# A change to a kernel

A Trainium2 kernel in raw Bass. Each change is traced through the code before it is run; then its result is given, and at the end why.

## The inputs

From the reference program:

~~~python
D_MODEL = 1024
BATCH = 1
SEQ = 256
DEPTH = 2
HEAD_DIM = 64
D_MIX = D_MODEL
POOL_WIDTH = D_MIX // 4
POOL_WINDOWS = (2, 4, 8, 16)
POOL_GROUP = POOL_WIDTH // len(POOL_WINDOWS)
MOBA_WIDTH = D_MIX // 4
MOBA_HEADS = MOBA_WIDTH // HEAD_DIM
MOBA_BLOCK = 256
MOBA_TOPK = 3
MOBA_QCHUNK = 32
DIL_WIDTH = D_MIX // 4
DIL_HEADS = DIL_WIDTH // HEAD_DIM
DILATIONS = ((128, 1), (512, 4), (2048, 16))
CONV_WIDTH = D_MIX - POOL_WIDTH - MOBA_WIDTH - DIL_WIDTH
CONV_KERNEL = 31
ROPE_THETA = 500000.0
ROPE_DIMS = HEAD_DIM // 4
D_FF = 2816
RMS_EPS = 1e-6
LN_EPS = 1e-5
NEG_INF = -1e30
OFF_POOL = 0
OFF_MOBA = OFF_POOL + POOL_WIDTH
OFF_DIL = OFF_MOBA + 3 * MOBA_WIDTH
OFF_CONV = OFF_DIL + 3 * DIL_WIDTH
D_IN = OFF_CONV + 2 * CONV_WIDTH
GRID_W = 64
CTX_LEN = 256
EPS = 1e-6
NEG_INF_2 = -1e30
MIX_WIDTH = D_MODEL
A_GROUPS = 4
A_CHUNK = 128
A_WIDTH = MIX_WIDTH // 2
A_GDIM = A_WIDTH // A_GROUPS
B_HEADS = 8
B_WIDTH = MIX_WIDTH - A_WIDTH
B_HDIM = B_WIDTH // B_HEADS
def setup_inputs(seed=0):
    out = dict(first_inputs(seed))
    for name, value in second_inputs(seed + 1).items():
        if name != "x":
            out[name + "_2"] = value
    return out
def setup_inputs(seed=0):
    import zlib
    import numpy as np
    out = dict(_drawn_inputs(seed))
    spreads = {}
    factors = {'conv_b': 6.396,
     'conv_ln_b': 8.0,
     'a_b_s_2': 3.235,
     'a_v_g_2': 5.624,
     'b_rpb_2': 6.343,
     'c_q_g_2': 8.0,
     'c_k_g_2': 8.0,
     'conv_b_2': 5.417}
    for name, (base, spread) in spreads.items():
        noise = np.random.default_rng([zlib.crc32(name.encode()), seed]).standard_normal(out[name].shape)
        drawn = base * np.exp(spread * noise) if base else spread * noise
        out[name] = __import__('jax').numpy.asarray(drawn.astype(out[name].dtype))
    for name, factor in factors.items():
        out[name] = (out[name] * factor).astype(out[name].dtype)
    return out
~~~

## The kernel

This version passes the check below. Parts that the changes do not touch are left out, as marked.

~~~python
from contextlib import ExitStack
import numpy as np
import concourse.bass as bass
from concourse import mybir
F = mybir.dt.float32
R = mybir.dt.float32r
I32 = mybir.dt.int32
ACT = mybir.ActivationFunctionType
ALU = mybir.AluOpType
AX = mybir.AxisListType.X
MUL, ADD, SUB = ALU.mult, ALU.add, ALU.subtract
DEPTH = 2
# ... lines 13 to 15 left out
C_ALL = {"ident": 128, "mean1024": 128, "mean256": 128, "headcols": 2, "rope1": 128, "rope2": 128, "invf": 1, "pick": 2}
# ... lines 17 to 21 left out
def columns(names):
# ... lines 23 to 30 left out
    def tick(self, key):
        self.count += self.step
        self.also(key)
        return self.sem, self.step
# ... lines 35 to 39 left out
class Counting:
    def any(self, *args, **kw):
        return self
# ... lines 43 to 50 stand in the diff
        for f in ("ffn1", "ffn2"):
            for j in range(11):
                out += [(f"{f}_gate", 11 * l + j), (f"{f}_up", 11 * l + j)]
            out += [(f"{f}_down", 11 * l + j) for j in range(11)]
            if f == "ffn1":
# ... lines 56 to 68 left out
def program(nc, a, out):
    with ExitStack() as ctx:
# ... lines 71 to 75 left out
        X = sb("X", [128, 2, 8, 256])
        xx = sb("xx", [128, 2, 8, 512], R)
        xh, xl = xx[:, 0, :, :], xx[:, 1, :, :]
        big = sb("big", [128, 11264])
        hh = sb("hh", [128, 2, 512], R)
        hl = sb("hl", [128, 2, 512], R)
        tmp = sb("tmp", [128, 6, 512])
# ... lines 83 to 93 left out
        pick = sb("pick", [128, 24])
# ... lines 95 to 98 left out
        ps = [ctx.enter_context(nc.psum_tensor(f"ps{i}", [128, 512], F)) for i in range(8)]
        signals = []
        def signal(name, step=1):
            signals.append(Signal(ctx.enter_context(nc.semaphore("s_" + name)), step))
            return signals[-1]
        vec_in, ca_in, pos_in = (signal(n, 16) for n in ("vec_in", "ca_in", "pos_in"))
        norm_in, x_in = signal("norm_in", 16), [signal(f"x_in{i}", 16) for i in range(2)]
        first_raw = [signal(f"first_raw{i}", 16) for i in range(2)]
        cb_in, ctx_in, out_done = (signal(n, 16) for n in ("cb_in", "ctx_in", "out_done"))
        raw_in = [signal(f"raw_in{i}", 16) for i in range(SLOTS)]
        ada_in = [signal(f"ada_in{i}", 16) for i in range(2)]
        bias_in = [signal(f"bias_in{i}", 16) for i in range(4)]
        product = signal("product")
        w_high, x_high, squared, rooted = (signal(n) for n in ("w_high", "x_high", "squared", "rooted"))
        gated, copied, exped, turned = (signal(n) for n in ("gated", "copied", "exped", "turned"))
        half, shifted, gain_row, table = (signal(n) for n in ("half", "shifted", "gain_row", "table"))
        evened = signal("evened")
        w_low, x_low, summed, scaled = (signal(n) for n in ("w_low", "x_low", "summed", "scaled"))
        normed, hidden, resid, tapped = (signal(n) for n in ("normed", "hidden", "resid", "tapped"))
        added, picked = signal("added"), signal("picked")
        roped, masked, row_max, divided = (signal(n) for n in ("roped", "masked", "row_max", "divided"))
# ... lines 120 to 125 stand in the diff
        def one(name):
            i, n = c1_at[name]
            return cb[:, i:i + n]
# ... lines 129 to 131 left out
        def v(name, k=0, n=1):
            i = v_at[name][0] + k
            return vec[:, i:i + n]
# ... lines 135 to 138 left out
        def both(t):
            return t.unsqueeze(1).to_broadcast([128, 2, 256])
        def T(i):
            return tmp[:, i, :]
        def mcol(l, c, k, s):
            return mod[:, l, 8 * c + k, s:s + 1]
        def stream(b, s):
            return X[:, s, 2 * b:2 * b + 2, :]
# ... lines 147 to 180 left out
        Xs = [by_token(X[:, q, :, :].rearrange("p k n -> p (k n)")) for q in range(2)]
        Ys = [by_token(big[:, 2048 * q:2048 * q + 2048]) for q in range(2)]
# ... lines 183 to 188 left out
        def piece_in(prev, b):
            return resid[prev, b if prev[0] != "mix" else b // 2 * 2 + 1]
        before = {("mix", 0): ("ffn1", 0), ("ffn2", 0): ("mix", 0), ("ffn1", 1): ("ffn2", 0), ("mix", 1): ("ffn1", 1),
                  ("ffn2", 1): ("mix", 1), ("final", 0, 0): ("ffn2", 1)}
        def gain(s, k):
            return v({"mix": "mix_norm"}.get(s[0], s[0] + "_norm"), 8 * s[1] + k)
        def ada_buf(f):
            return big[:, 5632 + 2048 * (f % 2):7680 + 2048 * (f % 2)]
        hc = big[:, 0:572].rearrange("p (c t) -> p c t", t=286)
        yc = big[:, 572:1084].rearrange("p (c t) -> p c t", t=256)
        qk = {n: big[:, 1084 + 512 * i:1596 + 512 * i] for i, n in enumerate(("qd", "kd", "qm", "km"))}
        vs = {n: big[:, 3132 + 512 * i:3644 + 512 * i].rearrange("p (a f) -> p a f", f=256)
              for i, n in enumerate(("vd", "vm"))}
        U = big[:, 9728:10272].rearrange("p (c t) -> p c t", t=272)
# ... lines 203 to 209 stand in the diff
        Ke = big[:, 2048:4096].rearrange("p (c t) -> p c t", t=512)
        Ve = big[:, 4096:6144].rearrange("p (a f) -> p a f", f=512)
        Ue = big[:, 6144:8192].rearrange("p (c t) -> p c t", t=512)
        VA = big[:, 8192:10240].rearrange("p (a f) -> p a f", f=512)
        bias_at = [aux[:, 0, :], aux[:, 1, :], big[:, 10240:10752], big[:, 10752:11264]]
        Qo = big[:, 0:2048].rearrange("p (c t) -> p c t", t=256)
        Ko = big[:, 2048:3072].rearrange("p (c t) -> p c t", t=512)
        Vo = big[:, 3072:4096].rearrange("p (a f) -> p a f", f=256)
        k_places = [big[:, 10240:10752], big[:, 10752:11264], cb[:, 768:1280], cb[:, 1280:1792]]
# ... lines 219 to 226 left out
        gain_diags = {"final": (T(2), T(3)), ("m", 0, 0): (T(0), T(1)), ("m", 0, 1): (big[:, 10240:10752], big[:, 10752:11264]),
# ... lines 228 to 345 left out
        def sync(sp):
# ... lines 347 to 353 left out
            sp.dma_start(X[:, 1, 0:4, :], a["x"][:, 0:4, :]).then_inc(*x_in[0].tick(0))
            sp.dma_start(raw[:, 0, 0:1024], first[:, 0:1024]).then_inc(*first_raw[0].tick(0))
            sp.dma_start(X[:, 1, 4:8, :], a["x"][:, 4:8, :]).then_inc(*x_in[1].tick(0))
# ... lines 357 to 364 left out
            sp.dma_start(ada_buf(0), a["w_ada"][0]).then_inc(*ada_in[0].tick(0))
            load(*order[7:9])
            sp.dma_start(ada_buf(1), a["w_ada"][1]).then_inc(*ada_in[1].tick(1))
# ... lines 368 to 371 left out
            sp.wait_ge(*product[("mix", 1), "out", 3])
            sp.dma_start(cb[:, 0:c2_n], a["c_two"]).then_inc(*cb_in.tick("two"))
            sp.dma_start(X[:, 1, :, :], a["ctx"]).then_inc(*ctx_in.tick(0))
# ... lines 375 to 384 left out
            for p in range(4):
                sp.wait_ge(*resid["out", p])
                sp.dma_start(out[:, 2 * p:2 * p + 2, :], X[:, 1, 2 * p:2 * p + 2, :]).then_inc(*out_done.tick(p))
            sp.wait_ge(*out_done[3])
        def tensor(pe):
# ... lines 390 to 393 left out
            def mm(o, lhsT, rhs, start, stop):
                return pe.matmul(o, lhsT, rhs, start=start, stop=stop, skip_group_check=True)
# ... lines 396 to 445 left out
            def tokens(u, banks, keys, tiles, x_waits=None, together=False, aside={}, last=True, source=None):
# ... lines 447 to 467 left out
                if last:
                    product.also(("unit", u))
            fills = [0]
            def ada_columns(g):
                pe.wait_ge(*half[g])
                pe.wait_ge(*picked[0])
# ... lines 474 to 479 stand in the diff
                fills[0] += 1
                g, i = f // 12, f % 12
                if f == 0:
                    pe.wait_ge(*gated["c"])
                if g and i == 0:
                    ada_columns(g - 1)
                pe.wait_ge(*ada_in[f % 2][f])
# ... lines 487 to 495 stand in the diff
                for t_ in range(2):
                    for h in range(2):
                        at = 256 * h + 128 * t_
                        m = mm(ps[b][:, 2 * t_:2 * t_ + 2], T(t)[:, at:at + 128], const("mean1024")[:, 0:2],
# ... lines 500 to 502 left out
            def spread(key, t, b, after):
                pe.wait_ge(*scaled[key, "diag"])
                claim(b)
                mm(ps[b][:, 0:256], const("mean256"), T(t)[:, 0:256], True, True).then_inc(*product.tick((key, "rs")))
                freed[b] = after
            def conv_down(s, l, streams, aside={}):
                steps = [(j, q) for j in range(9) for q in streams] + [(j, q) for q in streams for j in (9, 10)]
                for n, (j, q) in enumerate(steps):
                    u = unit["w_down", 11 * l + j]
                    pe.wait_ge(*w_low[u])
                    pe.wait_ge(*x_low[s, "h", n])
# ... lines 514 to 533 left out
            def gains(key, banks):
                for h, b in enumerate(banks):
                    claim(b)
                    pe.wait_ge(*gain_diag[key, h])
                    mm(ps[b][:, :], const("mean256"), gain_diags[key][h], True, True).then_inc(
# ... lines 539 to 551 left out
            def ctx_tokens(i):
# ... lines 553 to 557 left out
                m.then_inc(*product.tick(("ctx tokens", i)))
                freed[b] = copied["ctx tokens", i]
            def turn(s, p):
# ... lines 561 to 563 left out
                pe.wait_ge(*resid[prev, p if prev[0] == "mix" else 2 * (p // 2) + 1])
# ... lines 565 to 570 left out
            def to_tokens():
# ... lines 572 to 574 left out
                for b in range(4):
                    for c in range(4):
                        m = pe.transpose(ps[b][:, 128 * c:128 * c + 128],
                                         X[:, 1, 4 * (b // 2) + c, 128 * (b % 2):128 * (b % 2) + 128], const("ident"))
                    m.then_inc(*product.tick(("tokens", b)))
                    freed[b] = copied["tokens", b]
            def roots(s, b):
                spread(s, 4, b, copied[s, "roots"])
            def turns_beside(s):
                if s == ("ffn1", 0):
                    return {8: to_tokens}
                if before[s][0] == "mix":
                    return {8: lambda: turn(s, 3)}
                return {4: lambda: turn(s, 2), 5: lambda: turn(s, 3)}
            def down_tokens(s, name, l, then, aside):
# ... lines 590 to 598 left out
                for n in range(10):
                    pe.wait_ge(*w_low[unit[name, 11 * l + n]])
                    pe.wait_ge(*x_low[s, "h", n])
# ... lines 602 to 607 stand in the diff
                    product.also(("unit", unit[name, 11 * l + n]))
                pe.wait_ge(*w_low[unit[name, 11 * l + 10]])
                pe.wait_ge(*x_low[s, "h", 10])
# ... lines 611 to 619 left out
                product.also(("unit", unit[name, 11 * l + 10]))
            def ffn(tag, l, then, aside={}):
                s = (tag, l)
# ... lines 623 to 629 stand in the diff
                        banks = ffn_banks[(2 * j + i) % 3]
                        halves(unit[f"{tag}_{part}", 11 * l + j], banks, (s, part, j), x_waits if first else None, beside)
                        for c, b in enumerate(banks):
# ... lines 633 to 638 stand in the diff
                    for h, hd in H.pair_of(p):
                        if H.banks2(h) or q == 0:
                            claim(H.bank(h, q))
                        for w in hd["qk_in"]:
                            pe.wait_ge(*w)
                        mm(H.score(h, q), hd["q"](q), hd["k"](hd["W"][q]), True, True).then_inc(
                            *product.tick((H.name, "s", h, q)))
                        freed[H.bank(h, q)] = (masked if hd["mask"] else exped)[H.name, h, q if H.banks2(h) else 1]
            def turns(H, p):
                for h, hd in H.pair_of(p):
                    for q in range(2):
# ... lines 650 to 653 left out
                        for kc in range(hd["W"][q] // 128):
                            m = pe.transpose(ps[b][:, 128 * kc:128 * kc + 128], e[:, 128 * kc:128 * kc + 128],
                                             const("ident"))
# ... lines 657 to 673 left out
            def unit_scores(A, u):
                for j, (q, off, n) in enumerate(A.parts(u)):
                    for i, hd in A.pair_of(u):
# ... lines 677 to 680 left out
                        mm(ps[A.bank(u, i)][:, off:off + n], hd["q"](q), hd["k"], True, True).then_inc(
# ... lines 682 to 717 left out
            def mixer(l):
# ... lines 719 to 725 left out
                def rope(n, t):
# ... lines 727 to 729 left out
                    mm(ps[b][:, :], const("rope1"), T(t), True, True).then_inc(*product.tick((s, "rope", n)))
# ... lines 731 to 792 left out
            def out_proj(l, name, streams, x_waits, aside):
                order_ = [(0, q) for q in streams] + [(j, q) for q in streams for j in (1, 2, 3)]
                for n, (j, q) in enumerate(order_):
                    B = ("m", l, q)
                    tokens(unit[name, j], [n], [(B, "y", j)], (2 * q, 2 * q + 1), x_waits[q] if j == 0 else None, False,
                           aside.get((j, q), {}), last=q == streams[-1])
                    freed[n] = y_out[B, j]
            def even():
# ... lines 801 to 850 left out
                waits = [[[mixed["even", "x", k]] if k < 4 else [x_low["even", "o", 4 * q + k - 4]] for k in range(8)]
# ... lines 852 to 883 left out
            def odd():
# ... lines 885 to 913 left out
                def turn(x, t, b, lo, n):
# ... lines 915 to 917 left out
                    mm(ps[b][:, lo:lo + n], const("rope2"), T(t)[:, 0:n], True, True).then_inc(
# ... lines 919 to 980 left out
            for p in range(4):
                claim(4 + p)
                for t in range(2):
                    for c in range(2):
                        m = pe.transpose(ps[4 + p][:, 256 * c + 128 * t:256 * c + 128 * t + 128],
                                         Xs[0][:, t, 256 * p + 128 * c:256 * p + 128 * c + 128], const("ident"))
                m.then_inc(*product.tick(("out x", p)))
            for p in range(4):
                claim(p)
                pe.wait_ge(*normed["out", p // 2 * 2 + 1])
                for t in range(2):
                    for c in range(2):
                        m = pe.transpose(ps[p][:, 256 * c + 128 * t:256 * c + 128 * t + 128],
                                         Ys[0][:, t, 256 * p + 128 * c:256 * p + 128 * c + 128], const("ident"))
                m.then_inc(*product.tick(("out y", p)))
        def scalar(act):
# ... lines 997 to 1008 left out
                act.activation(tiny[:, 0:1], v("eps6"), f).then_inc(*table.tick(0))
            fills = [0]
            def fill():
# ... lines 1012 to 1020 stand in the diff
                    act.activation(tmp[:, 5, 0:256], ps[7][:, 256:512], ACT.Copy).then_inc(*half.tick(g))
            def root2(key, b, R_, eps):
# ... lines 1023 to 1054 left out
            def enter_first(s):
                act.wait_ge(*norm_in[0])
                for i in range(2):
                    act.wait_ge(*x_in[i][0])
                    for k in range(4 * i, 4 * i + 4):
                        act.activation(xh[:, k, 0:256], X[:, 1, k, :], ACT.Copy, scale=gain(s, k)).then_inc(
                            *x_high.tick((s, k)))
                    high_half(0, i)
                for b in range(4):
                    act.wait_ge(*product["tokens", b])
                    act.activation(piece(b), ps[b][:, :], ACT.Copy).then_inc(*copied.tick(("tokens", b)))
                for i in range(2):
                    high_half(1, i)
                for b in range(4):
                    act.wait_ge(*copied["tokens", b])
                    act.activation(T(b), piece(b), ACT.Square, accum_out=sq[:, b:b + 1]).then_inc(*squared.tick((s, b)))
                root(s)
# ... lines 1072 to 1079 stand in the diff
                if n >= 2:
                    act.wait_ge(*product[s, "h", n - 2])
                act.activation(pair(hh[:, n % 2, :]), hid[:, 2 * j:2 * j + 2, 256 * q:256 * q + 256],
                               ACT.Copy).then_inc(*x_high.tick((s, "h", n)))
            def ffn(tag, l, aside={}, beside_down={}):
                s = (tag, l)
                hid = big[:, 0:NF * 256].rearrange("p (c t) -> p c t", t=256)
                roots(s, 6)
                for j in range(11):
# ... lines 1089 to 1095 left out
                    act.activation(T(j % 2), T(j % 2), ACT.Silu).then_inc(*gated.tick((s, j)))
                    high_after(u)
                    high_after(u + 1)
                    if j in ADA_AT[s]:
# ... lines 1100 to 1169 left out
            def mixer(l):
# ... lines 1171 to 1187 left out
                act.activation(T(4), T(4), ACT.Sigmoid).then_inc(*gated.tick((s, "g")))
# ... lines 1189 to 1237 left out
                for c in range(2):
                    act.wait_ge(*gated[s, "ln", c])
# ... lines 1240 to 1268 left out
            def ctx_squares():
                C = ("pre", 0, 1)
                act.wait_ge(*modulated[0])
# ... lines 1272 to 1278 stand in the diff
                    act.activation(pair(T((3, 4, 5, 4)[b])), stream(b, 1), ACT.Square).then_inc(*squared.tick((C, b)))
            def ctx_root():
# ... lines 1281 to 1283 left out
            def ctx_tokens(i):
                act.wait_ge(*product["ctx tokens", 2 if i < 2 else 3])
                act.activation(half_of(Xs[1], 2 * (i % 2) + i // 2), ps[(4, 5, 6, 4)[i]][:, :], ACT.Copy).then_inc(
                    *copied.tick(("ctx tokens", i)))
# ... lines 1288 to 1407 left out
            def conv_ffn(l, streams, aside, chain):
# ... lines 1409 to 1426 left out
                def silu(j):
                    for c in range(ns):
                        t = conv_tile(ns, 1, j, c)
                        act.wait_ge(*tapped[s, 1, j, c])
                        act.activation(T(t), T(t), ACT.Silu).then_inc(*gated.tick((s, j, c)))
# ... lines 1432 to 1576 left out
            for p in range(4):
                act.wait_ge(*product["out x", p])
                act.activation(X[:, 1, 2 * p:2 * p + 2, :], pair(ps[4 + p][:, :]), ACT.Copy).then_inc(
                    *copied.tick(("out x", p)))
        def vector(dve):
# ... lines 1582 to 1588 left out
            def add_squares(key, b, acc, t):
# ... lines 1590 to 1592 left out
                dve.tensor_tensor(acc, acc, t, ADD).then_inc(*summed.tick((key, b)))
# ... lines 1594 to 1598 left out
                    dve.tensor_scalar(t[:, 128 * t_:128 * t_ + 128], const("ident"), R_[:, 2 + t_:3 + t_], 256.0, MUL,
                                      MUL).then_inc(*scaled.tick((key, "diag")))
            def x_low_parts(s, p):
                for c in range(2):
                    dve.wait_ge(*x_high[s, p])
                    dve.scalar_tensor_tensor(out=xl[:, 2 * p + c, 0:256], in0=ps[p][:, 256 * c:256 * c + 256],
                                             scalar=gain(s, 2 * p + c), in1=f32(xh[:, 2 * p + c, 0:256]), op0=MUL,
                                             op1=SUB).then_inc(*x_low.tick((s, "x", 2 * p + c)))
            def residual(s, b):
                dve.wait_ge(*product[s, "down", b])
                dve.scalar_tensor_tensor(out=piece(b), in0=ps[b][:, :], scalar=Rh[:, b % 2:b % 2 + 1], in1=piece(b),
                                         op0=MUL, op1=ADD).then_inc(*resid.tick((s, b)))
            def sums(s):
                dve.wait_ge(*squared[s, 3])
                dve.tensor_tensor(ss, sq[:, 0:2], sq[:, 2:4], ADD).then_inc(*summed.tick(s))
# ... lines 1614 to 1619 left out
                    dve.tensor_scalar(T(4)[:, 128 * t:128 * t + 128], const("ident"), Rc[:, t:t + 1], 256.0, MUL,
                                      MUL).then_inc(*scaled.tick((s, "diag")))
# ... lines 1622 to 1640 left out
            def enter_first(s):
                for i in range(2):
                    for k in range(4 * i, 4 * i + 4):
                        dve.wait_ge(*x_high[s, k])
                        dve.scalar_tensor_tensor(out=xl[:, k, 0:256], in0=X[:, 1, k, :], scalar=gain(s, k),
                                                 in1=f32(xh[:, k, 0:256]), op0=MUL, op1=SUB).then_inc(
                                                     *x_low.tick((s, "x", k)))
# ... lines 1648 to 1650 left out
                sums(s)
# ... lines 1652 to 1656 left out
            def hid_low(s, n, hid, j, q):
                dve.wait_ge(*x_high[s, "h", n])
                dve.tensor_tensor(pair(hl[:, n % 2, :]), hid[:, 2 * j:2 * j + 2, 256 * q:256 * q + 256],
                                  f32(pair(hh[:, n % 2, :])), SUB).then_inc(*x_low.tick((s, "h", n)))
            def add_up(s, part, j, i, t):
                for c, b in enumerate(ffn_banks[(2 * j + i) % 3]):
                    dve.wait_ge(*product[s, part, j, c])
                    dve.tensor_reduce(t[:, 256 * c:256 * c + 256], ps[b][:, :].rearrange("p (s t) -> p t s", s=2), AX,
                                      ADD).then_inc(*added.tick((s, part, j, c)))
            def ffn(tag, l, aside={}, beside_down={}):
# ... lines 1667 to 1672 stand in the diff
                        hid_low(s, 0, hid, 0, 0)
                        hid_low(s, 1, hid, 1, 0)
                    u = unit[f"{tag}_gate", 11 * l + j]
                    if j >= 2:
                        dve.wait_ge(*hidden[s, j - 2])
                    add_up(s, "gate", j, 0, T(j % 2))
                    dve.wait_ge(*copied[s, "roots"])
# ... lines 1680 to 1691 stand in the diff
                    if n >= 8 and n in beside_down:
                        beside_down[n]()
                    if n and (n < 10 or s == ("ffn2", 1)):
# ... lines 1695 to 1700 stand in the diff
                dve.wait_ge(angle.sem, angle.count)
            def angles():
                dve.wait_ge(*pos_in[0])
                angles_done(dve.tensor_copy(kk, ropes[:, 0, :].bitcast(I32)))
                angles_done(dve.tensor_scalar(ang, kk, const("invf"), None, MUL))
            def whole_turns(shift):
                MAGIC = 12582912.0
                angles_done(dve.tensor_scalar(kk, ang, float(1 / (2 * np.pi)), shift, MUL, ADD))
                angles_done(dve.tensor_scalar(kk, kk, MAGIC, None, ADD))
                angles_done(dve.tensor_scalar(kk, kk, -MAGIC, None, ADD))
            def remainders(which):
# ... lines 1712 to 1715 left out
                angles_done(dve.scalar_tensor_tensor(out=rr, in0=kk, scalar=-C1, in1=ang, op0=MUL, op1=ADD))
                angles_done(dve.scalar_tensor_tensor(out=rr, in0=kk, scalar=-C2, in1=rr, op0=MUL, op1=ADD))
                angles_done(dve.scalar_tensor_tensor(out=rr, in0=kk, scalar=-C3, in1=rr, op0=MUL, op1=ADD))
                if not which:
                    angles_done(dve.tensor_scalar(rr, rr, float(np.pi / 2), None, ADD))
                angles_done(dve.tensor_scalar(rr, rr, 3.1415925, -3.1415925, ALU.min, ALU.max), ("sin", which))
            def rope_pair(x, m, t, b, dst, cos, sin, t2, final):
# ... lines 1723 to 1726 left out
                dve.tensor_tensor(dst, dst, t2, ADD).then_inc(*roped.tick(final))
# ... lines 1728 to 1765 left out
            def out_low(H, p):
                high, low = H.out_at(p)
                dve.wait_ge(*x_high[H.name, "o", p])
                dve.tensor_tensor(low, ps[H.obank[p % len(H.obank)]][:, 0:256], f32(high), SUB).then_inc(*x_low.tick((H.name, "o", p)))
            def unit_maxima(A, u):
                for i, hd in A.pair_of(u):
                    S, parts = ps[A.bank(u, i)], A.parts(u)
                    dve.wait_ge(*product[A.name, "s", u, i])
                    if hd["mask"]:
                        for w in hd["mask_in"]:
                            dve.wait_ge(*w)
                        dve.tensor_tensor(S[:, 0:256], S[:, 0:256], hd["mask"](parts[0][0]), ADD).then_inc(
# ... lines 1778 to 1802 left out
            def mixer(l):
# ... lines 1804 to 1818 left out
                if l:
                    dve.wait_ge(*product[("mix", 0), "pool"])
                dve.tensor_tensor(U[:, :, 16:272], pair(ps[at["in", 0]][:, :]), both(Rb), MUL).then_inc(
                    *mixed.tick((s, "u")))
                dve.wait_ge(*gated[s, "g"])
# ... lines 1824 to 1827 left out
                def conv(n):
                    for k, c in taps[:n]:
                        wk = v("conv_w", 62 * l + 2 * k + c)
                        src = hc[:, c, k:k + 256]
                        if k == 0:
                            dve.wait_ge(*mixed[s, "h"])
                            dve.wait_ge(*cleared["hc", l])
# ... lines 1835 to 1844 left out
                def windows():
                    cnt = pair(one("invcnt"))
                    a, z = slice(0, 64), slice(64, 128)
                    dve.wait_ge(*cleared["u", l])
                    dve.wait_ge(*mixed[s, "u"])
                    dve.tensor_tensor(W1[:, :, 1:272], U[:, :, 1:272], U[:, :, 0:271], ADD).then_inc(*mixed.tick((s, "w2")))
                    conv(1)
                    dve.wait_ge(*mixed[s, "w2"])
                    dve.tensor_tensor(W2[:, 1, 3:272], W1[:, 1, 3:272], W1[:, 1, 1:270], ADD).then_inc(
                        *mixed.tick((s, "w4", 1)))
                    dve.tensor_tensor(W2[z, 0, 3:272], W1[z, 0, 3:272], W1[z, 0, 1:270], ADD).then_inc(
# ... lines 1856 to 1858 left out
                    dve.tensor_tensor(W1[:, 1, 7:272], W2[:, 1, 7:272], W2[:, 1, 3:268], ADD).then_inc(*mixed.tick((s, "w8")))
                    conv(1)
                    dve.wait_ge(*mixed[s, "w8"])
                    dve.tensor_tensor(W2[z, 1, 15:272], W1[z, 1, 15:272], W1[z, 1, 7:264], ADD).then_inc(
# ... lines 1863 to 1935 left out
                s2 = ("ffn2", l)
                for j in range(4):
                    dve.wait_ge(*product[s, "out", j])
                    dve.tensor_tensor(Xt[:, :, 256 * j:256 * j + 256], pair(ps[at["out", j]][:, :]),
                                      Xt[:, :, 256 * j:256 * j + 256], ADD).then_inc(*resid.tick((s, j)))
# ... lines 1941 to 1943 left out
                sums(s2)
                x_low_parts(s2, 3)
                roots(s2)
# ... lines 1947 to 1953 stand in the diff
                for n, (c, f) in enumerate(((1, 0), (2, 1), (4, 2), (5, 3))):
                    src = mod[:, l, 8 * c:8 * c + 8, :]
                    dve.wait_ge(*modulated[l, "sum"])
                    if n % 2 == 0:
                        i = dve.scalar_tensor_tensor(out=src, in0=src, scalar=1.0, in1=g[:, f], op0=ADD, op1=MUL)
# ... lines 1959 to 1961 left out
            def spread_low(key, s, p, t):
                dve.wait_ge(*x_high[key, p])
                dve.tensor_tensor(xl[:, 2 * p:2 * p + 2, 256 * s:256 * s + 256], pair(t),
                                  f32(xh[:, 2 * p:2 * p + 2, 256 * s:256 * s + 256]), SUB).then_inc(*x_low.tick((key, p)))
            def spread_norm(key, s, tiles, b, parts=range(4)):
                for p in parts:
                    dve.wait_ge(*product[key, "rs"])
                    if tiles[p] in tiles[:p]:
                        dve.wait_ge(*x_low[key, tiles.index(tiles[p])])
# ... lines 1971 to 1981 left out
            def gain_diagonals(key, *halves):
                for h in halves:
                    dve.tensor_tensor(gain_diags[key][h].rearrange("p (k n) -> p k n", n=128),
                                      const("ident").unsqueeze(1).to_broadcast([128, 4, 128]),
                                      gain_columns(key, h).unsqueeze(2).to_broadcast([128, 4, 128]), MUL).then_inc(
# ... lines 1987 to 1993 left out
            def bound_evict(B, b, bank):
# ... lines 1995 to 1997 left out
                if B[0] == "m":
                    rows = gain_rows[B][b // 2][:, 256 * (b % 2):256 * (b % 2) + 256]
# ... lines 2000 to 2003 left out
            def bound_sum(B, n):
# ... lines 2005 to 2009 left out
                dve.tensor_reduce(bound(q, ("sum", n)), m, AX, ADD).then_inc(*summed.tick((B, n)))
# ... lines 2011 to 2015 left out
            def bound_resid(B):
                q = B[2]
                bound_over(B, 0)
                for b in range(4):
                    dve.wait_ge(*y_out[B, 3])
                    dve.scalar_tensor_tensor(out=half_of(Xs[q], b), in0=half_of(Ys[q], b),
                                             scalar=bound(q, ("over", 0))[:, b % 2:b % 2 + 1], in1=half_of(Xs[q], b),
                                             op0=MUL, op1=ADD).then_inc(*resid.tick((*B, b)))
# ... lines 2024 to 2031 left out
            def bound_low(B, mods, *ps_):
                q = B[2]
                for p in ps_:
                    t = T(4 + p % 2)
                    if p >= 2:
                        dve.wait_ge(*x_low[norm_of(B), p - 2])
                    for c in range(2):
                        A, S = mods(2 * p + c, q)
                        dve.wait_ge(*x_high[norm_of(B), p])
                        dve.tensor_scalar(t[:, 256 * c:256 * c + 256], ps[turn_bank[B][p]][:, 256 * c:256 * c + 256],
                                          A, S, MUL, ADD).then_inc(*shifted_low.tick((norm_of(B), p)))
# ... lines 2043 to 2050 left out
            def even():
# ... lines 2052 to 2070 left out
                for t in range(4):
                    src, c = VA[:, t, :], cols(t)
                    for j in (2, 3):
                        dve.wait_ge(*gated["even", "va", j, t // 2])
# ... lines 2075 to 2085 left out
                for g, b in ((0, 4), (1, 5), (2, 0), (3, 3)):
# ... lines 2087 to 2090 left out
                    dve.tensor_tensor(t.rearrange("p (n i) -> p n i", i=128),
                                      ps[b][:, :].rearrange("p (n i) -> p n i", i=128),
                                      bs[:, g, :].unsqueeze(1).to_broadcast([128, 4, 128]), ADD).then_inc(
                                          *mixed.tick(("even", "gate", g)))
                    dve.wait_ge(*mixed["even", "gate", g])
                    dve.wait_ge(*gated["even", "u", g // 2, g % 2])
# ... lines 2097 to 2132 left out
            def conv_ffn(l, streams, aside, chain):
# ... lines 2134 to 2139 left out
                def sides(i, j, bs):
                    for c, b in enumerate(bs):
                        P3, T3 = pair(ps[b][:, :]), pair(T(conv_tile(ns, i, j, c)))
                        subs = [(c, slice(0, 2))] if ns == 2 else [(n, slice(n, n + 1)) for n in range(2)]
                        for k, sl in subs:
                            f = 132 * l + 22 * i + 2 * j + k
                            dve.wait_ge(*shifted[s, i, j, c, subs[-1][0]])
                            dve.scalar_tensor_tensor(out=T3[:, sl, 1:256], in0=P3[:, sl, 0:255], scalar=v("conv_w_2", f),
                                                     in1=T3[:, sl, 1:256], op0=MUL, op1=ADD).then_inc(
                                                         *tapped.tick((s, i, j, c, "left", k)))
                        for k, sl in subs:
                            f = 132 * l + 88 + 22 * i + 2 * j + k
                            dve.wait_ge(*tapped[s, i, j, c, "left", k])
                            dve.scalar_tensor_tensor(out=T3[:, sl, 0:255], in0=P3[:, sl, 1:256], scalar=v("conv_w_2", f),
                                                     in1=T3[:, sl, 0:255], op0=MUL, op1=ADD).then_inc(
                                                         *tapped.tick((s, i, j, c)))
                def multiply(j):
                    for c in range(ns):
                        dst = (hid[:, 2 * j + c:2 * j + c + 1, :] if ns == 2 else hid[:, 2 * j:2 * j + 2, :])
                        dve.wait_ge(*gated[s, j, c])
# ... lines 2160 to 2192 left out
            def odd():
# ... lines 2194 to 2225 left out
                def turn_k(n):
# ... lines 2227 to 2231 left out
                    dve.tensor_tensor(Ko[:, n, 0:256], Ko[:, n, 0:256], T(5)[:, at], ADD).then_inc(
# ... lines 2233 to 2276 left out
            dve.tensor_reduce(pick[:, :], const("ident").rearrange("p (g j) -> p j g", g=4)[:, 0:24, :], AX, ADD).then_inc(
# ... lines 2278 to 2286 left out
            def final_gains():
                dve.wait_ge(*x_low[C, 3])
# ... lines 2289 to 2320 left out
            for k in range(8):
                at = slice(256 * (k % 2), 256 * (k % 2) + 256)
                dve.wait_ge(*copied["out x", k // 2])
                dve.wait_ge(*product["out y", k // 2])
                dve.scalar_tensor_tensor(out=X[:, 1, k, :], in0=ps[k // 2][:, at], scalar=mcol(1, 5, k, 0),
# ... lines 2326 to 2340 stand in the diff
                pool.wait_ge(*bias_in[h % 4][h])
                if h:
                    pool.wait_ge(*biased[h - 1])
                t = pair(bias_at[h % 4])
                pool.tensor_tensor(t, t, both(two("near")), ADD).then_inc(*biased.tick(h))
# ... lines 2346 to 2401 left out
def _layout(i):
# ... lines 2403 to 2423 left out
    const = np.broadcast_to(np.array([[1e-6, 1e-5]], np.float32), (128, 2))
# ... lines 2425 to 2431 left out
    row = 2 * np.arange(2)[None, :, None] + (p // 64)[:, None, None]
# ... lines 2433 to 2465 left out
~~~

## The check

Each version is built for the chip and then run in the instruction-level simulator with its race detector on. The run must end, and the outputs must be finite and agree with the reference within bounds. A version can fail by a data race, a semaphore race, a deadlock, NaN or inf, wrong values, a read of memory that it has not written, or a refusal by the build. The simulator fills memory that was never written with NaN and refuses most reads of bytes that still belong to an earlier tile. The race detector takes semaphore waits and drains, with what follows from them, as order. Queue order serves between TensorE's matmuls and transposes, except in the row-tile case below; on another engine it does not order a compute instruction's write after an earlier compute instruction's read, whatever the distance. It also counts as data races, when nothing orders them, two engines on one PSUM bank and 32-partition quadrant, reads included; two matmuls from different row tiles of one tiling mode into one bank and quadrant; and two Pool instructions in which different Q7 cores both read or both write the same 16 partitions, the cores being counted from each operand's start partition. A wait on an engine's compute instruction covers its earlier compute instructions. Most reads of SBUF or PSUM bytes last written under another tensor's name are refused, padding included.

## Change 1, to the kernel above

~~~diff
--- before.py
+++ after.py
@@ -43,8 +43,11 @@
     wait_ge = then_inc = matmul = transpose = activation = tensor_copy = tensor_tensor = any
     tensor_scalar = scalar_tensor_tensor = tensor_reduce = reciprocal = memset = any
     bn_stats = bn_aggr = dma_start = any
-ADA_AT = {("ffn1", 0): (2, 3, 4, 5, 6, 7, 8, 9, 10), ("ffn2", 0): (1, 2, 3, 4, 5, 6, 7, 8, 9, 10),
-          ("ffn1", 1): (1, 2, 3, 4, 5, 6, 7, 8, 9, 10), ("ffn2", 1): (0, 1, 2, 3, 4, 5, 6, 7, 8)}
+ADA_AT = {("ffn1", 0): (2, 4, 6, 8, 10), ("ffn2", 0): (1, 3, 5, 7, 9, 10),
+          ("ffn1", 1): (1, 3, 5, 7, 9, 10), ("ffn2", 1): (0, 2, 4, 6, 8)}
+SUMS_AT = {("ffn1", 0): {16: 32},
+           ("ffn2", 0): {13: 36},
+           ("ffn1", 1): {6: 40, 19: 44}, ("ffn2", 1): {}}
 def weight_order():
     out = []
     for l in range(DEPTH):
@@ -120,6 +123,8 @@
         modulated, angle, centred, mixed = (signal(n) for n in ("modulated", "angle", "centred", "mixed"))
         gain_diag, y_out, shifted_low = (signal(n) for n in ("gain_diag", "y_out", "shifted_low"))
         biased, cleared = (signal(n) for n in ("biased", "cleared"))
+        rows_in = [signal(f"rows_in{i}", 16) for i in range(2)]
+        rows_summed, multiplied = signal("rows_summed"), signal("multiplied")
         def const(name):
             i, n = ca_at[name]
             return ca[:, i:i + n]
@@ -203,7 +208,15 @@
         W1 = big[:, 10272:10816].rearrange("p (c t) -> p c t", t=272)
         W2 = aux[:, :, :].rearrange("p a t -> p (a t)")[:, 0:544].rearrange("p (c t) -> p c t", t=272)
         cos1, sin1 = ropes[:, 0, :], ropes[:, 1, :]
-        cpad = big[:, 10816:11248].rearrange("p (k n) -> p k n", k=8)
+        strips = big[:, 10816:11136]
+        strip_c = strips[:, 22:278].rearrange("p (k n) -> p k n", k=8)
+        def c_strip(k, i):
+            return strips[:, 32 * k + 22 - 2 * i:32 * k + 54 - 2 * i]
+        def ones_strip(v):
+            return strips[:, 283 - v:315 - v]
+        rows = X[:, 1, :, :]
+        def row_sum(f):
+            return big[:, 9728 + 256 * (f % 4):9984 + 256 * (f % 4)]
         def ln_col(t):
             return bcol[:, t, 0:16]
         Qe = big[:, 0:2048].rearrange("p (c t) -> p c t", t=512)
@@ -474,6 +487,13 @@
                 for c in range(2):
                     o = ps[7][:, 48 * g:48 * g + 48].rearrange("p (f c s) -> p f c s", c=2, s=2)[:, :, c, :]
                     m = mm(o, tmp[:, 5, 128 * c:128 * c + 128], pick[:, :].rearrange("p (f s) -> p f s", s=2), True, True)
+                if g < 2:
+                    a, n = ((32, 1), (36, 3))[g]
+                    row = const("ident").rearrange("p (i j) -> p j i", i=4)[:, 24:24 + n, :]
+                    for c in range(2):
+                        o = ps[7][:, 4 * a:4 * a + 16 * n].rearrange("p (v i c s) -> p v i c s", i=4, c=2, s=2)[:, :, :, c, :]
+                        m = mm(o, tmp[:, 5, 128 * c:128 * c + 128], row.unsqueeze(3).to_broadcast([128, n, 4, 2]), True,
+                               True)
                 m.then_inc(*product.tick(("columns", g)))
             def fill():
                 f = fills[0]
@@ -487,9 +507,15 @@
                 w = ada_buf(f).rearrange("p (k n) -> p k n", k=8)
                 for k in range(8):
                     rows = slice(32 * (k % 4), 32 * (k % 4) + 32)
-                    m = mm(ps[7][rows, 256:512], cpad[:, k, 22 - 2 * i:54 - 2 * i], w[:, k, :], i == 0 and k < 4,
-                           i == 11 and k >= 4)
+                    m = mm(ps[7][rows, 256:512], c_strip(k, i), w[:, k, :], i == 0 and k < 4, i == 11 and k >= 4)
                 m.then_inc(*product.tick(("fill", f)))
+            def row_sums(a):
+                pe.wait_ge(*cleared["ones"])
+                pe.wait_ge(*rows_summed[a + 3])
+                for i in range(4):
+                    m = mm(ps[7][32 * i:32 * i + 32, 256:512], ones_strip((a - 36) // 4 if a >= 36 else 0), row_sum(a + i),
+                           False, False)
+                m.then_inc(*product.tick(("row sums", a + 3)))
             def stat(key, t, b, ready):
                 pe.wait_ge(*ready)
                 claim(b)
@@ -602,6 +628,8 @@
                     for f in range(2):
                         if f and n in aside:
                             aside[n]()
+                        if f and 11 + n in SUMS_AT[s]:
+                            row_sums(SUMS_AT[s][11 + n])
                         for b in range(4):
                             i = part(n, f, b, n + f == 0, False)
                     i.then_inc(*product.tick((s, "h", n)))
@@ -623,7 +651,7 @@
                 x_waits = [[x_low[s, "x", k]] for k in range(8)]
                 for j in range(11):
                     if s == ("ffn2", 1) and j == 10:
-                        ada_columns(3)
+                        ada_columns(2)
                     for i, part in enumerate(("gate", "up")):
                         first = j + i == 0
                         beside = turns_beside(s) if first else {(12 if s == ("ffn1", 0) else 4): lambda: roots(s, 6)} if j == 0 else {}
@@ -633,6 +661,8 @@
                             freed[b] = added[s, part, j, c]
                     if j in ADA_AT[s]:
                         fill()
+                    if j in SUMS_AT[s]:
+                        row_sums(SUMS_AT[s][j])
                 down_tokens(s, f"{tag}_down", l, then, aside)
             def scores(H, p):
                 for q in range(2):
@@ -1012,9 +1042,9 @@
                 f = fills[0]
                 fills[0] += 1
                 act.wait_ge(*product["fill", f])
-                if f + 2 < 48:
+                if f + 2 < 32:
                     act.dma_start(ada_buf(f), a["w_ada"][f + 2]).then_inc(*ada_in[f % 2].tick(f + 2))
-                if f % 12 == 11:
+                if f in (11, 23, 31):
                     g = f // 12
                     if g:
                         act.wait_ge(*product["columns", g - 1])
@@ -1072,8 +1102,8 @@
                 high(2)
                 high(3)
                 act.wait_ge(*vec_in[0])
-                act.wait_ge(*cleared["cpad"])
-                act.activation(cpad[:, :, 22:24], v("c", 0, 16).rearrange("p (k s) -> p k s", s=2), ACT.Silu).then_inc(
+                act.wait_ge(*cleared["strips"])
+                act.activation(strip_c[:, :, 0:2], v("c", 0, 16).rearrange("p (k s) -> p k s", s=2), ACT.Silu).then_inc(
                     *gated.tick("c"))
             def hid_high(s, n, hid, j, q, ready):
                 act.wait_ge(*ready)
@@ -1272,7 +1302,7 @@
                 act.wait_ge(*hidden[("ffn2", 1), 10])
                 table_of(ACT.Sqrt)
                 act.wait_ge(*ctx_in[0])
-                act.wait_ge(*product["columns", 3])
+                act.wait_ge(*product["columns", 2])
                 for b in range(4):
                     if b == 3:
                         act.wait_ge(*summed[C, 1])
@@ -1667,6 +1697,10 @@
                 s = (tag, l)
                 hid = big[:, 0:NF * 256].rearrange("p (c t) -> p c t", t=256)
                 for j in range(11):
+                    if j == 2 and s == ("ffn1", 0):
+                        row_budget[0] = 32
+                    if j == 0 and s == ("ffn2", 0):
+                        row_budget[0] = 96
                     if j in aside:
                         aside[j]()
                     if j == 10:
@@ -1680,12 +1714,14 @@
                     dve.wait_ge(*added[s, "gate", j, 1])
                     dve.tensor_tensor(pair(T(j % 2)), pair(T(j % 2)), both(Rb), MUL).then_inc(*normed.tick((s, "g", j)))
                     low_after(u)
+                    row_work(1)
                     add_up(s, "up", j, 1, T(2 + j % 2))
                     dve.wait_ge(*gated[s, j])
                     dve.wait_ge(*added[s, "up", j, 1])
                     dve.tensor_tensor(hid[:, 2 * j:2 * j + 2, :], pair(T(j % 2)), pair(T(2 + j % 2)), MUL).then_inc(
                         *hidden.tick((s, j)))
                     low_after(u + 1)
+                    row_work(2)
                 for n in range(11):
                     if n >= 1 and n + 1 < 11:
                         hid_low(s, n + 1, hid, n + 1, 0)
@@ -1695,6 +1731,30 @@
                         low_after(unit[f"{tag}_down", 11 * l + n - 1])
                     if n < 8 and n in beside_down:
                         beside_down[n]()
+                    row_work(2)
+            def row_steps():
+                for f in range(32, 48):
+                    for k in range(8):
+                        c = strip_c[:, k, 0:1]
+                        if k % 4 == 0:
+                            dve.wait_ge(*rows_in[k // 4][f])
+                        if k:
+                            dve.wait_ge(*multiplied[f, k - 1])
+                            i = dve.scalar_tensor_tensor(out=row_sum(f), in0=rows[:, k, :], scalar=c, in1=row_sum(f),
+                                                         op0=MUL, op1=ADD)
+                        else:
+                            dve.wait_ge(*gated["c"])
+                            if f >= 36:
+                                dve.wait_ge(*product["row sums", f // 4 * 4 - 1])
+                            i = dve.tensor_scalar(row_sum(f), rows[:, 0, :], c, None, MUL)
+                        i.then_inc(*(rows_summed.tick(f) if k == 7 else multiplied.tick((f, k))))
+                        yield
+            row_chain, row_budget = row_steps(), [0]
+            def row_work(n):
+                n = min(n, row_budget[0])
+                row_budget[0] -= n
+                for _ in range(n):
+                    next(row_chain)
             ang, kk, rr = aux[:, 0, 0:256], aux[:, 1, 0:256], aux[:, 0, 256:512]
             def angles_done(i, key=0):
                 i.then_inc(*angle.tick(key))
@@ -1947,7 +2007,7 @@
                 low_after(unit["w_out", 4 * l + 3])
             def modulation(l):
                 flat = mod[:, l, :, :].rearrange("p c s -> p (c s)")
-                dve.wait_ge(*product["columns", 3])
+                dve.wait_ge(*product["columns", 2])
                 dve.tensor_tensor(flat, ps[7][:, 96 * l:96 * l + 96], v("b_ada", 96 * l, 96), ADD).then_inc(
                     *modulated.tick((l, "sum")))
                 g = v("norm_g", 64 * l, 64).rearrange("p (f k s) -> p f k s", k=8, s=2)
@@ -2326,15 +2386,35 @@
                                          in1=X[:, 1, k, :], op0=MUL, op1=ADD).then_inc(
                                              *resid.tick(("out", k // 2)))
         def gpsimd(pool):
-            pool.memset(cpad[:, :, :], 0.0).then_inc(*cleared.tick("cpad"))
+            pool.memset(strips, 0.0).then_inc(*cleared.tick("strips"))
+            pool.wait_ge(*cleared["strips"])
+            pool.memset(strips[:, 310:311], 1.0).then_inc(*cleared.tick("ones"))
+            def load_half(f, h):
+                pool.dma_start(rows[:, 4 * h:4 * h + 4, :], a["w_ada"][f][:, 1024 * h:1024 * h + 1024].rearrange(
+                    "p (k n) -> p k n", k=4)).then_inc(*rows_in[h].tick(f))
+            def sum_rows(fs):
+                load_half(fs[0], 0)
+                load_half(fs[0], 1)
+                for f in fs[:-1]:
+                    pool.wait_ge(*multiplied[f, 3])
+                    load_half(f + 1, 0)
+                    pool.wait_ge(*rows_summed[f])
+                    load_half(f + 1, 1)
+            pool.wait_ge(*product["tokens", 3])
+            pool.wait_ge(*x_low[("ffn1", 0), "x", 7])
+            sum_rows(range(32, 36))
             for l in range(DEPTH):
-                pool.wait_ge(*cleared["u", 0] if l else cleared["cpad"])
+                pool.wait_ge(*cleared["u", 0] if l else cleared["ones"])
+                pool.wait_ge(*product["row sums", 47 if l else 35])
                 pool.wait_ge(*x_low[("ffn1", l), "h", 10])
                 pool.memset(hc[:, :, 0:30], 0.0).then_inc(*cleared.tick(("hc", l)))
                 pool.wait_ge(*cleared["hc", l])
                 if l:
                     pool.wait_ge(*product[("mix", 0), "pool"])
                 pool.memset(U[:, :, 0:16], 0.0).then_inc(*cleared.tick(("u", l)))
+                if l == 0:
+                    pool.wait_ge(*product[("mix", 0), "t", 7, 1])
+                    sum_rows(range(36, 48))
             pool.wait_ge(*cleared["u", 1])
             pool.wait_ge(*cb_in["two"])
             for h in range(8):
~~~

### Trace

1. Hunks in order.
- `ADA_AT` is thinned to 5, 6, 6 and 5 fills; `SUMS_AT` places `row_sums(32/36/40/44)`.
- New semaphores are `rows_in` (two, step 16), `rows_summed` and `multiplied`.
- `cpad` becomes `strips` (big 10816:11136), with `c_strip`, `ones_strip`, `rows` = X[:,1] and `row_sum(f)` = four 256-column slots at big 9728:10752.
- `ada_columns` gains a second pick of PSUM rows 24.. for g<2, into ps[7] columns 4a onward.
- `fill` uses `c_strip`; `row_sums` is new; `down_tokens` and `ffn` on PE call it; `ada_columns(3)` becomes `(2)`.
- ACT: fills end at 32, halves fall at f 11, 23 and 31; Silu writes `strip_c`; the wait becomes columns 2.
- DVE: `row_budget`, `row_work(1)`, `row_work(2)` twice, and the `row_steps` chain; `modulation` waits columns 2.
- Pool: memsets, `sum_rows(range(32, 36))`, then `range(36, 48)`, and a wait on row sums before the hc memset.

2. Strip geometry. c of chunk k stands at 22+32k. `c_strip(k, i)` is 32k+22-2i to 32k+54-2i, so c lands at output rows 2i and 2i+1. The next chunk's c is at 32k+54, outside since the end is exclusive. The previous one's is at 32k-10 and 32k-9, below the lowest start 32k (i=11). The fill arithmetic holds.

3. Fill counts. The old printed lists hold 9+10+10+9 = 38 of 48, so 10 fills sit in left-out code. The new lists hold 22, and 22+10 = 32, matching `if f + 2 < 32`. Group 2 has 8 fills; its unused rows 16..23 are written from zero columns and stay finite.

4. Which row do the ones reach? `pool.memset(strips[:, 310:311], 1.0)` and `strips[:, 283 - v:315 - v]` put the one at output row 310-283+v = 27+v. The second pick is `[:, 24:24 + n, :]`, which reads rows 24 to 24+n-1. For g=0, row 27 is written and row 24 read. For g=1, rows 27, 28 and 29 are written and rows 24, 25 and 26 read. The rows read receive only zero strip columns, so modulation chunks 32..47 would come out as b_ada alone: wrong values if the run ends.

5. Memory of the new buffers. `row_sum` slots overlap U and W1 (9728:10816), not strips. The Pool memset of U waits `product["row sums", 35]`. Mixer 0's DVE write of U comes after later PE products, on the same semaphore. hid ends at 5632 and ada buffers at 9728, so neither overlaps. All SBUF operands are fp32 and full 128 partitions.

6. X[:,1] as the landing place. The first load waits `product["tokens", 3]` and `x_low[("ffn1", 0), "x", 7]`. The latter follows ACT's x_high reads, which DVE waited on, and DVE's own reads. The second batch waits row sums 35, after the DVE reads of `rows`. The later ctx load waits `product[("mix", 1), "out", 3]`, which follows row sums 47 in PE order. Closed, as far as printed lines show. The two halves h reuse `rows_in[h]` with one load in flight each, because the next half waits `multiplied[f, 3]` or `rows_summed[f]`.

7. Does the first batch run to its end? The budget of 32 is set at j=2 of ffn1 0. Three steps per j for j=2..10 give 27; five more are taken by down n=2. f=35, k=7 is step 32. PE wants `rows_summed[35]` in `row_sums(32)` at 16 = 11+5, n=5. DVE at n=2 depends only on earlier PE work, so this completes. f=32..35 take no row-sums wait.

8. The second batch, ffn2 0. The budget is 96 at j=0. Each j takes `row_work(1)` and `row_work(2)`: 3 steps, so j=0..10 take 33. Indices: f=36 is 0..7, f=37 is 8..15, f=38 is 16..23, f=39 is 24..31, and index 32 is f=40, k=0. The j=10 iteration takes index 30 in `row_work(1)` and 31 and 32 in `row_work(2)`. Thus f=40, k=0 is issued before DVE leaves j=10.

9. What does index 32 wait for? First `rows_in[0][40]`: Pool issues that load after `multiplied[39, 3]`, already met. Then `dve.wait_ge(*product["row sums", f // 4 * 4 - 1])`, for f=40 `("row sums", 39)`. That tick is the last line of `row_sums(36)`. `SUMS_AT` for ("ffn2", 0) is `{13: 36}`, and no j equals 13, so it runs in `down_tokens` where 11+n = 13, n=2.

10. Can PE reach n=2 of the down loop with DVE stopped there? The loop opens each n with `pe.wait_ge(*x_low[s, "h", n])`. At j=10 DVE issues only `hid_low(s, 0, hid, 0, 0)` and `hid_low(s, 1, hid, 1, 0)`. Item 2 comes from `if n >= 1 and n + 1 < 11: hid_low(s, n + 1, ...)` at n=1, in a loop after j=10. DVE waits for row sums 39, PE for x_low item 2, and that item sits behind DVE's wait in its own in-order queue. The counts are monotone, so no other increment of `product` can stand in: PE can issue nothing beyond n=1.

11. Could a left-out line break the cycle? Those in `down_tokens` before n=0 add PE work only. `x_low` item 2 has one producer, the printed `hid_low`, and the budget and step counts are all printed. The cycle stands on every schedule.

12. Remaining places. In ffn1 1 a like cycle would follow. 22 steps in ffn2's down bring the total to 55, and j=0..2 bring it to 64. Index 64 (f=44) then waits row sums 43 at j=3, before `add_up(s, "up", 3, ...)`. PE gives that only at j=6, yet gate 5 needs the bank set (10%3 = 7%3) of the up part of j=3. PE would stop as well.

13. Races met earlier. The Pool memsets are separated by a wait on `cleared["strips"]`. `row_sums(32)` uses columns 256:512 of ps[7], after fill 0 opened the group and before ACT's half copy of group 0, which waits fill 11. `ada_columns(0)` waits `half[0]` before the next group opens. Nothing printed fails before the stall.

14. Weighing: the wrong strip offset in step 4 can show only in finished outputs. The stall in ffn2 of layer 0 comes first and is certain by the printed counts. Forecast: the run stops there with DVE and PE waiting on each other, a deadlock.

Verdict before the run: it deadlocks (chance of passing: 2 in 100).

### Result

The version deadlocked.

~~~text
DeadlockException: Deadlock detected!
simulate(): machine quiescent with 36 timeline(s) still parked — deadlock:
  core 0 I-13478: parked on SemWait { wait: SyncWait { sync_type: semaphore, id: 120, ant_name: Some("s_product"), wait_mode: sem_ge_imm, wait_value: Some(195), wait_reg: None }, receive_overhead_ns: 8 }
  core 0 I-16669: parked on SemWait { wait: SyncWait { sync_type: semaphore, id: 120, ant_name: Some("s_product"), wait_mode: sem_ge_imm, wait_value: Some(194), wait_reg: None }, receive_overhead_ns: 7 }
  core 0 I-19512: parked on SemWait { wait: SyncWait { sync_type: semaphore, id: 160, ant_name: Some("s_multiplied"), wait_mode: sem_ge_imm, wait_value: Some(60), wait_reg: None }, receive_overhead_ns: 8 }
  core 0 I-19730: parked on SemWait { wait: SyncWait { sync_type: semaphore, id: 134, ant_name: Some("s_w_low"), wait_mode: sem_ge_imm, wait_value: Some(75), wait_reg: None }, receive_overhead_ns: 0 }
[cut]
~~~

## Trying a fix

Steps 8 to 10 found this fault: `s_multiplied` 60 is 7·8+4, Pool's wait for `multiplied[40, 3]`; product 194 is likely DVE's wait for row sums 39. The message is cut. The budget must pause at each group's reuse; step 4's ones row needs mending too.

~~~diff
--- before.py
+++ after.py
@@ -48,5 +48,5 @@
 SUMS_AT = {("ffn1", 0): {16: 32},
            ("ffn2", 0): {13: 36},
-           ("ffn1", 1): {6: 40, 19: 44}, ("ffn2", 1): {}}
+           ("ffn1", 1): {5: 40, 20: 44}, ("ffn2", 1): {}}
 def weight_order():
     out = []
@@ -486,6 +486,7 @@
                 pe.wait_ge(*picked[0])
                 for c in range(2):
-                    o = ps[7][:, 48 * g:48 * g + 48].rearrange("p (f c s) -> p f c s", c=2, s=2)[:, :, c, :]
-                    m = mm(o, tmp[:, 5, 128 * c:128 * c + 128], pick[:, :].rearrange("p (f s) -> p f s", s=2), True, True)
+                    o = ps[7][:, 48 * g:48 * g + (32 if g == 2 else 48)].rearrange("p (f c s) -> p f c s", c=2, s=2)[:, :, c, :]
+                    m = mm(o, tmp[:, 5, 128 * c:128 * c + 128],
+                           pick[:, 0:(16 if g == 2 else 24)].rearrange("p (f s) -> p f s", s=2), True, True)
                 if g < 2:
                     a, n = ((32, 1), (36, 3))[g]
@@ -1701,5 +1702,7 @@
                         row_budget[0] = 32
                     if j == 0 and s == ("ffn2", 0):
-                        row_budget[0] = 96
+                        row_budget[0] = 32
+                    if j == 6 and s == ("ffn1", 1):
+                        row_budget[0] = 32
                     if j in aside:
                         aside[j]()
@@ -1732,4 +1735,6 @@
                     if n < 8 and n in beside_down:
                         beside_down[n]()
+                    if n == 3 and s == ("ffn2", 0):
+                        row_budget[0] = 32
                     row_work(2)
             def row_steps():
@@ -2389,5 +2394,5 @@
             pool.memset(strips, 0.0).then_inc(*cleared.tick("strips"))
             pool.wait_ge(*cleared["strips"])
-            pool.memset(strips[:, 310:311], 1.0).then_inc(*cleared.tick("ones"))
+            pool.memset(strips[:, 307:308], 1.0).then_inc(*cleared.tick("ones"))
             def load_half(f, h):
                 pool.dma_start(rows[:, 4 * h:4 * h + 4, :], a["w_ada"][f][:, 1024 * h:1024 * h + 1024].rearrange(
~~~

Index 32 now follows `hid_low` item 4, hence product h 2 and row sums 39. Index 64 follows gate 6, hence row sums 43. Steps number 16+16, then 15+17, ending at n=8 before PE's n=9. Column 307 gives rows 24 to 26. `ada_columns(2)` stops before columns 128:144, which it would have overwritten with zeros. Left-out asides and earlier users of the row-sum slots remain the risk, as do wrong values that the stall hid. Chance of passing: 77 in 100.

The patched version passed the check.

The pass confirms that the four batches of 32 steps run to their end, and that the patched version keeps the outputs within bounds; it was not run on a chip. The patch cures the cycle and keeps the change's fills and row sums. It gives up DVE's early start on f=40 and f=44, and moves row sums 40 one iteration of j earlier and row sums 44 one item later. No run tested the mends at column 307, in `ada_columns(2)` or in `SUMS_AT` alone.

## Why change 1 failed

The deciding rule comes from the code: a wait may not stand, in its engine's program order, ahead of an instruction that the other engine needs in order to reach the awaited tick. Before the change, DVE had no `row_steps` and so no wait on row sums between its `hid_low` items. A chip would hang too; the Trainium skill's page on debugging hangs lists unsatisfiable semaphore waits as a cause.

The trace in hindsight. The forecast of a deadlock was right, and by the right cycle; steps 8 to 10 decided it, and 33 steps against 32 recount correctly. Step 10 leaves out one point: each n of PE's loop opens with `pe.wait_ge(*w_low[unit[name, 11 * l + n]])`, and the wait on `x_low` comes second. The message's wait for `s_w_low` 75 is likely the sync engine's; the cycle through item 2 holds. Step 3 overlooked that `ada_columns(2)` writes ps[7] columns 96:144, over the sums that `ada_columns(0)` put at 128:144: by the code a further wrong-value fault, not run alone. Step 4's offset fault also holds by the code, not run alone; the patched version puts the one at column 307, which gives row 24+v. Step 12's second stall, not run, is removed by the renewed budgets and `5: 40`. Step 3's ten remaining fills rested on left-out code.

To carry over. When work on one engine is metered out between other instructions and waits on a reused buffer, count the steps to each reuse and check that the releasing instruction on the other engine needs nothing issued later on the first.
